# A change to a kernel

A Trainium2 kernel in Tile. Each change is traced through the code before it is run; then its result is given, and at the end why.

## The reference

~~~python
import numpy as np
def setup_inputs():
    batch, seq_len, d_model = (16, 2048, 256)
    return {'w': np.random.randn(d_model).astype(np.float32) * 0.1, 'u': np.random.randn(d_model).astype(np.float32), 'k': np.random.randn(batch, seq_len, d_model).astype(np.float32), 'v': np.random.randn(batch, seq_len, d_model).astype(np.float32)}
def reference(w: np.ndarray, u: np.ndarray, k: np.ndarray, v: np.ndarray) -> np.ndarray:
    batch, seq_len, d_model = k.shape
    output = np.zeros_like(v)
    for b in range(batch):
        aa = np.zeros(d_model, dtype=np.float32)
        bb = np.zeros(d_model, dtype=np.float32)
        pp = np.full(d_model, -1e+38, dtype=np.float32)
        for t in range(seq_len):
            kk = k[b, t, :].copy()
            vv = v[b, t, :].copy()
            ww = u + kk
            qq = np.maximum(pp, ww)
            e1 = np.exp(pp - qq)
            e2 = np.exp(ww - qq)
            output[b, t, :] = (e1 * aa + e2 * vv) / (e1 * bb + e2 + 1e-08)
            ww = pp - w + kk
            qq = np.maximum(ww, kk)
            e1 = np.exp(ww - qq)
            e2 = np.exp(kk - qq)
            aa = e1 * aa + e2 * vv
            bb = e1 * bb + e2
            pp = qq
    return output.astype(np.float32)
import numpy as _np_drawn
_drawn = setup_inputs
def setup_inputs():
    _np_drawn.random.seed(64133007)
    return _drawn()
~~~

## The kernel

This version passes the check below.

~~~python
from contextlib import ExitStack
import concourse.bass as bass
import concourse.tile as tile
from concourse import bass_utils, mybir
from concourse._compat import with_exitstack
F32 = mybir.dt.float32
F32R = mybir.dt.float32r
BF16 = mybir.dt.bfloat16
ALU = mybir.AluOpType
ACT = mybir.ActivationFunctionType
@with_exitstack
def kernel_body(
    ctx: ExitStack,
    tc: tile.TileContext,
    w: bass.AP,
    u: bass.AP,
    k: bass.AP,
    v: bass.AP,
    out: bass.AP,
):
    nc = tc.nc
    K = tc.keep_in_program_order
    PE, DVE, SC, POOL, SP = nc.tensor, nc.vector, nc.scalar, nc.gpsimd, nc.sync
    B, T, Dm = k.shape
    HS = 64
    TC = 2 * HS
    NST = T // TC
    D = 2 * Dm
    NP = 4 * NST
    RING = 12
    LAG = 10
    BYSP = 4
    EARLY = 10
    NK, NV, NVB, NRD, NOT = 8, 8, 2, 2, 3
    RS = 2.0 ** -20
    CAP = 54.0
    BIG = 1e30
    SLOT = 3.9
    LINK = 0.06
    consts = ctx.enter_context(tc.tile_pool(name="consts", bufs=1))
    kpool = ctx.enter_context(tc.tile_pool(name="kpool", bufs=NK))
    vpool = ctx.enter_context(tc.tile_pool(name="vpool", bufs=NV))
    vbpool = ctx.enter_context(tc.tile_pool(name="vbpool", bufs=NVB))
    rpool = ctx.enter_context(tc.tile_pool(name="rpool", bufs=NRD))
    opool = ctx.enter_context(tc.tile_pool(name="opool", bufs=NOT))
    small = ctx.enter_context(tc.tile_pool(name="small", bufs=2))
    psx = ctx.enter_context(tc.tile_pool(name="psx", bufs=1, space=bass.MemoryType.PSUM))
    psn = ctx.enter_context(tc.tile_pool(name="psn", bufs=1, space=bass.MemoryType.PSUM))
    pst = ctx.enter_context(tc.tile_pool(name="pst", bufs=1, space=bass.MemoryType.PSUM))
    pss = ctx.enter_context(tc.tile_pool(name="pss", bufs=1, space=bass.MemoryType.PSUM))
    GE, NE = ALU.is_ge, ALU.not_equal
    def select(ap, cmp, fill, base, cm, pattern):
        K(POOL.affine_select(out=ap, in_=ap, pattern=pattern, compare_op=cmp,
                             fill=fill, base=base, channel_multiplier=cm))
    def matrix(name, dt):
        return consts.tile([128, 128], dt, tag=name, name=name)
    def fill(ap, value):
        K(DVE.memset(ap.bitcast(F32) if ap.dtype == F32R else ap, value))
    def rows_of(x, n):
        c, p = divmod(n, 4)
        return x[4 * p:4 * p + 4, c * TC:(c + 1) * TC, :].rearrange("n t d -> t n d")
    KR, VR, VB = {}, {}, {}
    def load_k(n):
        if n < BYSP:
            KR[n] = vpool.tile([128, 4, Dm], F32, tag="vr", name="kf")
            K(SP.dma_start(out=KR[n], in_=rows_of(k, n)))
        else:
            KR[n] = kpool.tile([128, 4, Dm], F32R, tag="kr", name="kr")
            K(POOL.dma_start(out=KR[n], in_=rows_of(k, n)))
    def load_v(n):
        vr = vpool.tile([128, 4, Dm], F32, tag="vr", name="vr")
        K((SP if n < BYSP else POOL).dma_start(out=vr, in_=rows_of(v, n)))
        VR[n] = vr
    WU = consts.tile([128, 2, Dm], F32R, tag="WU", name="WU")
    def rows_wu(x, g0):
        K(POOL.dma_start(out=WU[g0::32, :, :], in_=bass.AP(
            tensor=x.tensor, offset=x.offset, ap=[[0, (128 - g0 + 31) // 32], [0, 2], list(x.ap[0])])))
    load_k(0)
    rows_wu(w, 0)
    rows_wu(u, 65)
    K(SC.preload_act_table_set("natural_log_exp_and_others"))
    Z = consts.tile([128, D], BF16, tag="Z", name="Z")
    K(DVE.memset(Z, 0.0))
    M1, I1 = matrix("M1", F32), matrix("I1", F32)
    K(DVE.memset(M1, -1.0))
    K(DVE.memset(I1, 0.0))
    idle = pss.tile([128, D], F32, tag="st", name="idle")
    for j in range(10):
        K(PE.matmul(idle, Z[:, 0:128], Z, start=True, stop=True, skip_group_check=True))
    select(M1, GE, 0.0, -1, -1, [[1, 128]])
    select(I1, NE, 1.0, 0, -1, [[1, 128]])
    COf = matrix("COf", F32)
    for h in range(2):
        K(POOL.iota(COf[HS * h:HS * h + HS, :], pattern=[[0, 2], [1, HS]], base=-HS // 2 - h, channel_multiplier=0,
                    allow_small_or_imprecise_dtypes=True))
    for g in (2, 3):
        select(COf, NE, 1.0, -32 * g - 1, 1, [[0, 128]])
    NLE, NLZ, CO = matrix("NLE", F32R), matrix("NLZ", F32R), matrix("CO", F32R)
    K(DVE.tensor_scalar(NLE, M1, 0.5, None, ALU.add))
    for h in range(2):
        fill(NLE[HS * h:HS * h + HS, HS * (1 - h):HS * (2 - h)], 0.0)
    K(DVE.tensor_tensor(NLZ, NLE, I1, ALU.add))
    K(DVE.tensor_copy(CO, COf))
    OH = consts.tile([128, 56], BF16, tag="OH", name="OH")
    fill(OH, 0.0)
    for h in range(2):
        fill(OH[HS * h:HS * h + HS, 22 + h:23 + h], 1.0)
        fill(OH[HS * h:HS * h + 1, 30 + h:31 + h], 1.0)
    Sel = consts.tile([128, 3, 2, 2, 4, 2], F32, tag="Sel", name="Sel")
    fill(Sel, 0.0)
    Lx = matrix("Lx", F32)
    K(POOL.tensor_scalar(Lx, M1, -1.0, None, ALU.mult))
    for h in range(2):
        select(Lx, NE, 1.0, -(HS * h + HS - 1), 1, [[0, 128]])
    SelM = Sel.rearrange("p a h x c i -> p (a h x c i)")
    def make_selector():
        for j, r in ((0, 64), (1, 0), (2, 8)):
            for h in range(2):
                select(Sel[:, j, h], NE, 1.0, -r - h, 1, [[-16, 2], [-2, 4], [-32, 2]])
    mats = {name: matrix(name, BF16) for name in ("Id", "IdN", "L", "LN")}
    def make_matrices():
        for h in range(2):
            fill(Lx[HS * h:HS * h + HS, HS * (1 - h):HS * (2 - h)], 0.0)
        for name, x, s in (("Id", I1, 1.0), ("IdN", I1, RS), ("L", Lx, 1.0), ("LN", Lx, RS)):
            K(DVE.tensor_single_scalar(mats[name], x, s, op=ALU.mult))
    EZR = consts.tile([128, 4, RING, 2, D], BF16, tag="EZR", name="EZR")
    def ez(n):
        return EZR[:, :, n % RING]
    X = psx.tile([128, 2, 2, D], F32, tag="X", name="X")
    def round_k(n):
        kr = kpool.tile([128, 4, Dm], F32R, tag="kr", name="kr")
        K(DVE.tensor_copy(kr, KR[n]))
        KR[n] = kr
    def logs(n, q, a):
        km = KR[n].rearrange("p (i n) d -> p i (n d)", i=2)
        for i in range(2):
            g = 32 * (2 * q + i)
            K(PE.matmul(X[:, a, i, :], CO[g:g + 1 + q, :], WU[g:g + 1 + q].rearrange("p n d -> p (n d)"),
                        start=True, stop=False, tile_position=(g, 0), skip_group_check=True))
        for i in range(2):
            K(PE.matmul(X[:, a, i, :], (NLE, NLZ)[q], km[:, i, :], start=False, stop=True, skip_group_check=True))
    def exps(n, q, a):
        K(SC.activation(ez(n)[:, q], X[:, a], ACT.Exp))
    def cast_v(n):
        vb = vbpool.tile([128, 4, Dm], BF16, tag="vb", name="vb")
        K((DVE if n < EARLY else POOL).tensor_copy(vb, VR.pop(n)))
        VB[n] = vb
    def times_v(n):
        vb = VB.pop(n).rearrange("p (i n) d -> p i (n d)", i=2)
        K(DVE.tensor_mul(ez(n)[:, 2:4], ez(n)[:, 0:2], vb.unsqueeze(1).broadcast_to([128, 2, 2, D])))
    AS, D1, L1, A0, FR, BC, A2 = range(7)
    U_of = [consts.tile([128, 7, 32, 3], F32, tag=f"U{j}", name=f"U{j}") for j in range(2)]
    G_of = [consts.tile([128, 3, 32, 3], F32, tag=f"G{j}", name=f"G{j}") for j in range(2)]
    TB_of = [consts.tile([128, 2, 32, 3], F32, tag=f"TB{j}", name=f"TB{j}") for j in range(2)]
    CB_of = [consts.tile([128, 4, 128], BF16, tag=f"CB{j}", name=f"CB{j}") for j in range(2)]
    AB = consts.tile([128, 2, 32, 3], F32, tag="AB", name="AB")
    st = {}
    def state_start():
        for j in range(2):
            K(POOL.memset(CB_of[j], 0.0))
            K(POOL.memset(U_of[j][:, FR, :, 0:1], -BIG))
            K(POOL.memset(G_of[j][:, :, :, 0:1], 0.0))
        K(POOL.memset(U_of[0][:, D1, :, 0:1], -100.0))
        K(POOL.memset(U_of[0][:, L1, :, 0:1], 0.0))
        K(POOL.memset(TB_of[0][:, :, :, 0:1], 0.0))
    def sums(n):
        c, p = divmod(n, 4)
        if p == 0:
            st[c, "tot"] = pst.tile([128, 256], F32, tag="tot", name="tot")
        t = st[c, "tot"]
        for x in range(2):
            s = 22 - 16 * x - 2 * p
            for j in range(4):
                q, i = divmod(j, 2)
                K(PE.matmul(t[32 * j:32 * j + 32, :], OH[:, s:s + 32], ez(n)[:, 2 * q, i, 256 * x:256 * x + 256],
                            start=p == 0 and x == 0, stop=p == 3 and x == 1,
                            tile_position=(0, 32 * j), skip_group_check=True))
    def copy_sums(c):
        ts = small.tile([128, 256], F32, tag="ts", name="ts")
        K(DVE.tensor_copy(ts, st.pop((c, "tot"))))
        st[c, "ts"] = ts
    def turn(c):
        TS = pss.tile([128, 6, 2, 2, 8], F32, tag="st", name="TS")
        ts = st.pop((c, "ts"))
        for b in range(2):
            K(PE.matmul(TS[:, :, :, b, :], ts[:, 128 * b:128 * b + 128], SelM, start=True, stop=True,
                        skip_group_check=True))
        st[c, "TSp"] = TS
    def copy_turn(c):
        TS = small.tile([128, 6, 32], F32, tag="TS", name="TS")
        K(DVE.tensor_copy(TS, st.pop((c, "TSp")).rearrange("p a x b m -> p a (x b m)")))
        st[c, "TS"] = TS
    def state_logs(c):
        K(SC.activation(U_of[c % 2][:, D1:D1 + 2, :, 1:3],
                        st[c, "TS"][:, 2:6, :].rearrange("p (a h) x -> p a x h", a=2), ACT.Ln))
    def state_frames(c):
        U = U_of[c % 2]
        K(DVE.tensor_tensor(U[:, FR, :, 1:3], U[:, L1, :, 0:2], U[:, L1, :, 1:3], ALU.add))
        flat = [U[:, j].rearrange("p x h -> p (x h)") for j in (AS, FR, D1)]
        K(DVE.tensor_tensor_scan(flat[0], flat[1], flat[2], 0.0, ALU.add, ALU.max))
    def state_offsets(c):
        U = U_of[c % 2]
        K(DVE.tensor_tensor(U[:, BC, :, 1:3], U[:, AS, :, 0:2], U[:, FR, :, 1:3], ALU.add))
        K(DVE.tensor_tensor(U[:, A0, :, 1:3], U[:, AS, :, 1:3], U[:, BC, :, 1:3], ALU.subtract))
        K(DVE.tensor_scalar(U[:, A2, :, 1:3], U[:, BC, :, 1:3], -1.0, -CAP, ALU.mult, ALU.max))
    def state_next(c):
        K(DVE.tensor_copy(U_of[(c + 1) % 2][:, D1:D1 + 2, :, 0], U_of[c % 2][:, AS:L1 + 1:2, :, 2]))
    def state_weights(c):
        K(SC.activation(G_of[c % 2][:, :, :, 1:3], U_of[c % 2][:, 0:7:3, :, 1:3], ACT.Exp, scale=-1.0))
    def state_chain(c):
        G, TB, TS = G_of[c % 2], TB_of[c % 2], st.pop((c, "TS"))
        K(DVE.tensor_mul(TB[:, :, :, 1:3], TS[:, 0:4, :].rearrange("p (a h) x -> p a x h", a=2),
                         G[:, 0, :, 1:3].unsqueeze(1).broadcast_to([128, 2, 32, 2])))
        for a in range(2):
            K(DVE.tensor_tensor_scan(AB[:, a].rearrange("p x h -> p (x h)"), G[:, 1].rearrange("p x h -> p (x h)"),
                                     TB[:, a].rearrange("p x h -> p (x h)"), 0.0, ALU.mult, ALU.add))
    def state_spread(c):
        CB, G = CB_of[c % 2], G_of[c % 2]
        K(DVE.tensor_mul(bass.AP(tensor=CB.tensor, offset=CB.offset, ap=[list(CB.ap[0]), [64, 2], [32, 2], [129, 4], [4, 8]]),
                         AB[:, :, :, 0:2].rearrange("p a (b m) h -> p a h b m", b=4),
                         G[:, 2, :, 1:3].rearrange("p (b m) h -> p h b m", b=4).unsqueeze(1).broadcast_to([128, 2, 2, 4, 8])))
    def state_keep(c):
        K(DVE.tensor_copy(TB_of[(c + 1) % 2][:, :, :, 0], AB[:, :, :, 2]))
    def turn_back(c):
        CT = pss.tile([128, 128], F32, tag="st", name="CT")
        for b in range(4):
            K(PE.matmul(CT, CB_of[c % 2][:, b, :], mats["Id"], start=b == 0, stop=b == 3, skip_group_check=True))
        st[c, "CT"] = CT
    def copy_back(c):
        cb = small.tile([128, 128], BF16, tag="cb", name="cb")
        K(DVE.tensor_copy(cb, st.pop((c, "CT"))))
        st[c, "cb"] = cb
    def inject(c):
        cb = st.pop((c, "cb"))
        r0 = 4 * c % RING
        for q in (1, 0):
            for h in range(2):
                r, x = HS * h + HS - 1, 32 * (2 * q + h)
                K(SP.dma_start(
                    out=EZR[r:r + 1, 2 * (1 - q), r0:r0 + 4, :, :].rearrange("o p i (b x) -> o (p i b) x", b=4),
                    in_=cb[x:x + 32, :]))
    RD, NUM, OT = {}, {}, {}
    def apply(out_tile, n, names, q0):
        for s in range(2):
            for i in range(2):
                for h in range(2):
                    r, o = HS * h, HS * ((h + i) % 2)
                    K(PE.matmul(out_tile[o:o + HS, i, :], mats[names[s]][r:r + HS, r:r + HS],
                                ez(n)[r:r + HS, q0 + s, i, :], start=s == 0, stop=s == 1,
                                tile_position=(r, o), skip_group_check=True))
    def den(n, a):
        apply(X[:, a], n, ("L", "Id"), 0)
    def log_den(n, a):
        rd = rpool.tile([128, 2, D], F32, tag="rd", name="rd")
        K(SC.activation(rd, X[:, a], ACT.Ln, scale=RS))
        RD[n] = rd
    def inverse(n):
        K(SC.activation(RD[n], RD[n], ACT.Exp, scale=-1.0))
    def num(n):
        NUM[n] = psn.tile([128, 2, D], F32, tag="num", name="num")
        apply(NUM[n], n, ("LN", "IdN"), 2)
    def mult(n):
        o = opool.tile([128, 4, Dm], F32, tag="ot", name="ot")
        K(DVE.tensor_mul(o.rearrange("p (i n) d -> p i (n d)", i=2), NUM.pop(n), RD.pop(n)))
        OT[n] = o
    def store(n):
        c, p = divmod(n, 4)
        o = OT.pop(n)
        K(SP.dma_start(out=out[4 * p:4 * p + 2, c * TC:(c + 1) * TC, :].rearrange("n t d -> t n d"), in_=o[:, 0:2, :]))
        for h in range(2):
            t0 = c * TC + HS * (1 - h)
            K(SP.dma_start(out=out[4 * p + 2:4 * p + 4, t0:t0 + HS, :].rearrange("n t d -> t n d"),
                           in_=o[HS * h:HS * h + HS, 2:4, :]))
    ops = {}
    def step(name, eng, cost, fn, args=(), after=(), behind=(), due=0.0, port=False, take=None, give=(), move=None):
        ops[name] = dict(eng=eng, cost=cost, fn=fn, args=args, after=after, behind=behind, due=due, port=port,
                         take=take, give=give, move=move)
    for n in range(NP):
        c = n // 4
        t = SLOT * n
        e = LAG * SLOT
        last = SLOT * (4 * c + 3)
        early = n < BYSP
        q = "SP" if early else "POOL"
        qc = 0.6 if early else 0.85
        if n:
            step(("LK", n), q, qc, load_k, (n,), behind=[("LK", n - 1)], due=t - 14 * SLOT, take=("V", -1 - n) if early else ("K", n), move=0.524)
            step(("LV", n), q, qc, load_v, (n,), behind=[("LV", n - 1)], due=t - 9 * SLOT, take=("V", n), move=0.524)
        else:
            step(("LK", n), "-", 0.0, None, take=("V", -1 - n), move=0.524)
            step(("LV", n), q, qc, load_v, (n,), take=("V", n), move=0.524)
        if early:
            step(("RK", n), "DVE", 0.7, round_k, (n,), [("LK", n)], due=t - 2 * SLOT, port=True, take=("K", n),
                 give=[("V", -1 - n)])
        src = ("RK", n) if early else ("LK", n)
        for j in range(2):
            step(("L", j, n), "PE", 0.8, logs, (n, j), [src], [("L", 1 - j, n - 1 + j)], t - 1.5 * SLOT, take=("X", (j, n)),
                 give=[("K", n)] if j else [])
            step(("X", j, n), "ACT", 0.94, exps, (n, j), [("L", j, n), ("NUM", n - RING), ("S", n - RING)],
                 [("X", 1 - j, n - 1 + j)], t, give=[("X", (j, n))])
        step(("CV", n), "DVE" if n < EARLY else "POOL", 0.7 if n < EARLY else 1.05, cast_v, (n,), [("LV", n)],
             [("CV", n - 1)], t, True, ("VB", n), [("V", n)])
        step(("TV", n), "DVE", 1.25, times_v, (n,), [("X", 1, n), ("CV", n)], [("TV", n - 1)], t + 2 * SLOT, True,
             None, [("VB", n)])
        step(("S", n), "PE", 0.32, sums, (n,), [("TV", n)] + ([("CS", c - 1)] if n % 4 == 0 else []), [("S", n - 1)],
             t + 3 * SLOT)
        if n % 4 == 3:
            chain = (("CS", "DVE", 0.40, copy_sums, ("S", n)), ("TU", "PE", 0.60, turn, ("CS", c), ("BK", c - 1)),
                     ("CT", "DVE", 0.33, copy_turn, ("TU", c)), ("SL", "ACT", 0.30, state_logs, ("CT", c)),
                     ("FR", "DVE", 0.55, state_frames, ("SL", c), ("SN", c - 1)),
                     ("OF", "DVE", 0.50, state_offsets, ("FR", c)), ("SW", "ACT", 0.35, state_weights, ("OF", c)),
                     ("CH", "DVE", 0.95, state_chain, ("SW", c), ("KP", c - 1)),
                     ("SS", "DVE", 0.43, state_spread, ("CH", c)), ("TK", "PE", 0.35, turn_back, ("SS", c)),
                     ("BK", "DVE", 0.29, copy_back, ("TK", c)))
            for name, eng, cost, fn, *after in chain:
                step((name, c), eng, cost, fn, (c,), after, due=last + 1)
            step(("IN", c), "SP", 2.4, inject, (c,), [("BK", c)], due=last - 9, move=0.0)
            if c + 1 < NST:
                step(("SN", c), "DVE", 0.20, state_next, (c,), [("OF", c)], due=last + 2 * SLOT)
                step(("KP", c), "DVE", 0.20, state_keep, (c,), [("CH", c)], due=last + 2 * SLOT)
        step(("DEN", n), "PE", 0.55, den, (n,), [("IN", c)], [("DEN", n - 1)], t + e, take=("X", ("d", n)))
        step(("LN", n), "ACT", 0.95, log_den, (n,), [("DEN", n)], [("INV", n - 1)], t + e, take=("RD", n),
             give=[("X", ("d", n))])
        step(("INV", n), "ACT", 0.95, inverse, (n,), [("LN", n)], due=t + e)
        step(("NUM", n), "PE", 0.55, num, (n,), [("IN", c), ("TV", n)], [("NUM", n - 1)], t + e + 1, take=("N", n))
        step(("MUL", n), "DVE", 1.26, mult, (n,), [("NUM", n), ("INV", n)], [("MUL", n - 1)], t + e + 2, take=("OT", n),
             give=[("N", n), ("RD", n)])
        step(("ST", n), "SP", 1.6, store, (n,), [("MUL", n)], due=t + e + 4, move=0.524)
        step(("SD", n), "-", 0.0, None, after=[("ST", n)], give=[("OT", n)])
    step("sel", "POOL", 3.6, make_selector, due=0)
    step("start", "POOL", 1.6, state_start, due=1)
    step("mats", "DVE", 1.3, make_matrices, due=6 * SLOT)
    for name in ops:
        if name[0] == "TU":
            ops[name]["after"].append("sel")
        elif name[0] in ("SL", "FR"):
            ops[name]["after"].append("start")
        elif name[0] in ("DEN", "NUM", "TK"):
            ops[name]["after"].append("mats")
    free = {"K": NK, "V": NV, "X": 2, "N": 1, "RD": NRD, "OT": NOT, "VB": NVB}
    free = {x: [(0.0, j) for j in range(m)] for x, m in free.items()}
    at = {"POOL": 3.5, "SP": 1.3, "ACT": 5.0, "DVE": 4.5, "PE": 5.6, "-": 0.0}
    need, users = {}, {}
    for name, o in ops.items():
        o["after"] = [(x, 1) for x in o["after"] if x in ops] + [(x, 0) for x in o["behind"] if x in ops]
        need[name] = len(o["after"])
        for x, kind in o["after"]:
            users.setdefault(x, []).append((name, kind))
    ready = {name: 0.0 for name in ops if not need[name]}
    held, port, hbm, out_end = {}, 0.0, 0.0, 0.0
    while ready:
        best = {}
        for name, t in ready.items():
            o = ops[name]
            t = max(t, at[o["eng"]], port if o["port"] else 0.0)
            if o["take"]:
                if not free[o["take"][0]]:
                    continue
                t = max(t, min(free[o["take"][0]])[0])
            best.setdefault(o["eng"], []).append((t, o["due"], name))
        pick = []
        for eng, some in best.items():
            t0 = min(some, key=lambda x: x[0])[0]
            pick.append(min((x for x in some if x[0] <= t0 + 0.2), key=lambda x: x[1]))
        t, _, name = min(pick, key=lambda x: x[:2])
        o = ops[name]
        del ready[name]
        end = t + o["cost"]
        if o["eng"] != "-":
            at[o["eng"]] = end
        if o["port"]:
            port = end
        args = list(o["args"])
        if o["take"]:
            buf = min(free[o["take"][0]])
            free[o["take"][0]].remove(buf)
            held[o["take"]] = buf[1]
            if o["take"][0] == "X":
                args.append(buf[1])
        elif o["give"] and o["give"][0][0] == "X":
            args.append(held[o["give"][0]])
        if name[0] == "LN":
            args.append(held["X", ("d", name[1])])
        done = end + LINK
        if o["move"] is not None:
            rate = 0.35 if end < 36 else 0.40
            if name[0] == "ST":
                out_end = max(out_end, end + 0.3) + o["move"] / rate * (2 if hbm > end else 1)
                hbm += o["move"] / rate
                done = out_end + 1.6
            else:
                hbm = max(hbm, end + 0.3) + o["move"] / rate
                done = max(end + 1.9, hbm + 1.6 if o["move"] else 0.0)
        for x in o["give"]:
            free[x[0]].append((done, held.pop(x)))
        if o["fn"]:
            o["fn"](*args)
        for x, kind in users.get(name, ()):
            need[x] -= 1
            ops[x]["when"] = max(ops[x].get("when", 0.0), done if kind else end)
            if not need[x]:
                ready[x] = ops[x]["when"]
    assert not any(need.values())
_INS = ['w', 'u', 'k', 'v']
_OUTS = [((16, 2048, 256), 'float32')]
def kernel(**inputs):
    import numpy as _np
    import concourse.bacc as _bacc
    import concourse.tile as _tile
    from concourse import mybir as _mybir
    from concourse.bass_utils import run_bass_kernel_spmd as _run
    nc = _bacc.Bacc("TRN2", target_bir_lowering=False, num_devices=1)
    arrays, args = {}, []
    for name in _INS:
        a = _np.ascontiguousarray(inputs[name])
        if a.dtype.kind in "iu":
            a = a.astype(_np.int64)
        arrays[f"in_{name}_dram"] = a
        args.append(nc.dram_tensor(f"in_{name}_dram", a.shape, _mybir.dt.from_np(a.dtype), kind="ExternalInput").ap())
    for i, (shape, dtype) in enumerate(_OUTS):
        dt = _mybir.dt.from_np(_np.dtype(dtype))
        args.append(nc.dram_tensor(f"out_{i}_dram", shape, dt, kind="ExternalOutput").ap())
    with _tile.TileContext(nc) as tc:
        kernel_body(tc, *args)
    r = _run(nc, [arrays], core_ids=[0])
    got = tuple(r.results[0][f"out_{i}_dram"] for i in range(len(_OUTS)))
    return got[0]
~~~

## The check

Each version is built for the chip and then run in the instruction-level simulator with its race detector on. The run must end, and the outputs must be finite and agree with the reference within bounds. A version can fail by a data race, a semaphore race, a deadlock, NaN or inf, wrong values, a read of memory that it has not written, or a refusal by the build. The simulator fills memory that was never written with NaN and refuses most reads of bytes that still belong to an earlier tile. Tile gives a tile its slot at its first write; tiles of one tag take their slots in the order in which the code first writes them, while other ready work may be reordered; a deadlock over slots is found when the kernel is built.

## Change 1, to the kernel above

~~~diff
--- before.py
+++ after.py
@@ -37,6 +37,7 @@
     BIG = 1e30
     SLOT = 3.9
     LINK = 0.06
+    SPARE = 0.25
     consts = ctx.enter_context(tc.tile_pool(name="consts", bufs=1))
     kpool = ctx.enter_context(tc.tile_pool(name="kpool", bufs=NK))
     vpool = ctx.enter_context(tc.tile_pool(name="vpool", bufs=NV))
@@ -84,9 +85,12 @@
     M1, I1 = matrix("M1", F32), matrix("I1", F32)
     K(DVE.memset(M1, -1.0))
     K(DVE.memset(I1, 0.0))
-    idle = pss.tile([128, D], F32, tag="st", name="idle")
-    for j in range(10):
-        K(PE.matmul(idle, Z[:, 0:128], Z, start=True, stop=True, skip_group_check=True))
+    TOT = pst.tile([128, 256], F32, tag="tot", name="TOT")
+    TURN = pss.tile([128, 512], F32, tag="turn", name="TURN")
+    def zeros(m):
+        for j in range(m):
+            K(PE.matmul(TURN[:, 320:512], Z[:, 0:128], Z[:, 0:192], start=True, stop=True, skip_group_check=True))
+    zeros(26)
     select(M1, GE, 0.0, -1, -1, [[1, 128]])
     select(I1, NE, 1.0, 0, -1, [[1, 128]])
     COf = matrix("COf", F32)
@@ -165,9 +169,7 @@
         K(POOL.memset(TB_of[0][:, :, :, 0:1], 0.0))
     def sums(n):
         c, p = divmod(n, 4)
-        if p == 0:
-            st[c, "tot"] = pst.tile([128, 256], F32, tag="tot", name="tot")
-        t = st[c, "tot"]
+        t = TOT
         for x in range(2):
             s = 22 - 16 * x - 2 * p
             for j in range(4):
@@ -177,10 +179,10 @@
                             tile_position=(0, 32 * j), skip_group_check=True))
     def copy_sums(c):
         ts = small.tile([128, 256], F32, tag="ts", name="ts")
-        K(DVE.tensor_copy(ts, st.pop((c, "tot"))))
+        K(DVE.tensor_copy(ts, TOT))
         st[c, "ts"] = ts
     def turn(c):
-        TS = pss.tile([128, 6, 2, 2, 8], F32, tag="st", name="TS")
+        TS = TURN[:, 0:192].rearrange("p (a x b m) -> p a x b m", a=6, x=2, b=2)
         ts = st.pop((c, "ts"))
         for b in range(2):
             K(PE.matmul(TS[:, :, :, b, :], ts[:, 128 * b:128 * b + 128], SelM, start=True, stop=True,
@@ -222,7 +224,7 @@
     def state_keep(c):
         K(DVE.tensor_copy(TB_of[(c + 1) % 2][:, :, :, 0], AB[:, :, :, 2]))
     def turn_back(c):
-        CT = pss.tile([128, 128], F32, tag="st", name="CT")
+        CT = TURN[:, 192:320]
         for b in range(4):
             K(PE.matmul(CT, CB_of[c % 2][:, b, :], mats["Id"], start=b == 0, stop=b == 3, skip_group_check=True))
         st[c, "CT"] = CT
@@ -347,6 +349,7 @@
         for x, kind in o["after"]:
             users.setdefault(x, []).append((name, kind))
     ready = {name: 0.0 for name in ops if not need[name]}
+    pe = at["PE"]
     held, port, hbm, out_end = {}, 0.0, 0.0, 0.0
     while ready:
         best = {}
@@ -370,6 +373,9 @@
             at[o["eng"]] = end
         if o["port"]:
             port = end
+        if o["eng"] == "PE":
+            zeros(int((t - pe - SPARE) / 0.085) if t > pe + SPARE else 0)
+            pe = end
         args = list(o["args"])
         if o["take"]:
             buf = min(free[o["take"][0]])
~~~

### Trace

1. The hunks in order.
- `SPARE = 0.25`: a Python constant.
- `idle` and its 10 matmuls go. `TOT` (pool `pst`, tag "tot", [128,256] fp32) and `TURN` (pool `pss`, tag "turn", [128,512] fp32) are allocated once. `zeros(m)` issues m matmuls into `TURN[:, 320:512]`, and `zeros(26)` runs at the start.
- `sums` writes `TOT` instead of one tile per chunk.
- `copy_sums` reads `TOT`. `turn` writes `TURN[:, 0:192]`.
- `turn_back` writes `TURN[:, 192:320]`.
- `pe = at["PE"]`: Python only.
- Before the function of each PE step, a count of `zeros` matmuls fills the modelled gap.

2. PSUM space. `X` is 2·2·512 fp32 = 8 KiB, 4 banks. `num` is 2·512 fp32, 2 banks. `TOT` is 1 KiB, padded to 1 bank. `TURN` is 512·4 = 2048 bytes, exactly 1 bank. Tag "st" has no tile left, since `idle`, `TS` and `CT` all moved. The total is 8 of 8 banks, so it fits.

3. Operands of `zeros`. The stationary operand is `Z[:, 0:128]` bf16 and the moving operand is `Z[:, 0:192]` bf16. The output is 128 partitions × 192 fp32 columns (320..511, bytes 1280..2047), inside one bank. `Z` is written by `K(DVE.memset(Z, 0.0))` before `zeros(26)`. The count is `int(...)` of a positive number when `t > pe + SPARE`, and 0 otherwise. All legal.

4. Shapes of the views. 6·2·2·8 = 192, so m = 8, as in the old tile. `TS[:, :, :, b, :]` addresses 6·2·8 = 96 columns, and `SelM` has 3·2·2·4·2 = 96. For b = 0 the columns are 0..7, 16..23, …, 176..183; b = 1 fills the others. `copy_turn` merges `(x b m)` into 32 contiguous columns. `CT` is 128 columns, matching `mats["Id"]`. The ranges 0:192, 192:320 and 320:512 are disjoint.

5. Is any column of `TURN` read before it is written? `copy_turn` reads 0:192 after both matmuls of `turn`, through `("CT", ..., ("TU", c))`. `copy_back` reads 192:320 after `turn_back`, whose b = 0 matmul has `start=True` and writes all 128 columns on 128 partitions. Columns 320:512 have no reader. No NaN is read.

6. Can a `zeros` matmul break an open accumulation group? The Trainium skill, page "PSUM — Partial Sum Buffer", states that a first matmul clears the written-bits of its whole 2 KiB bank on the quadrants it writes, keeps the data, and makes a later accumulating matmul overwrite. `zeros` has `start=True` on all four quadrants of the `TURN` bank, so one landing between b = 0 and b = 3 of `turn_back` would lose the partial sum. In the code, `zeros(...)` is called before `o["fn"](*args)`, and `turn_back` issues its four matmuls in one call. Each is wrapped in `K = tc.keep_in_program_order`. All of them also write the same bank of one tile, and the same page states that matmuls start and complete in program order. For chunk 0, chunk 7 and chunk 15 the PE stream reads zeros…, TK b0, b1, b2, b3, then the zeros of the next PE step. The group stays whole.

7. `turn` uses `start=True, stop=True` on both matmuls. The b = 1 matmul clears the bits of b = 0's columns, and nothing accumulates onto them afterwards. Zeros issued between `turn` and `copy_turn` clear bits only and write columns 320:512, so `TS` keeps its data. The same holds for `CT` between `turn_back` and `copy_back`.

8. The group in `TOT` spans four calls, `sums(4c)` to `sums(4c+3)`, and zeros fall between them. `TOT` lies in pool `pst` and `TURN` in `pss`; both are live throughout, so they hold different banks, and the clear covers only the bank of the output. For c = 1, n = 4 has p = 0, and at x = 0 each j = 0..3 starts on its own quadrant 32j. That clears the bits left by chunk 0 and overwrites columns 0:256. The groups of `logs` and `apply` are each issued in one call and sit in the `X` and `num` banks. None is touched.

9. Overwrite of `TOT` before it is read. The old slot release of tag "tot" is gone. The step `("S", n)` has `[("CS", c - 1)] if n % 4 == 0`, so `copy_sums(c-1)` is traced before `sums(4c)`: CS 0 before S 4, CS 7 before S 32, CS 14 before S 60. `("CS", ..., ("S", n))` with n = 4c+3 puts the read after the last write, and `behind=[("S", n - 1)]` chains the four calls. Tile derives the read-after-write and write-after-read waits from that traced order on one tile.

10. Overwrite inside `TURN`. The tag "st" releases are gone too. `("TU", c)` follows `("BK", c - 1)`, which ends the chain TU, CT, SL, FR, OF, SW, CH, SS, TK, BK of chunk c−1. So `copy_turn(c-1)` and `copy_back(c-1)` are both traced before `turn(c)`. `turn_back(c)` follows `("SS", c)`, which lies after CT c and so after TU c. Every reader precedes the next writer of its columns.

11. Bank collision. Between TU c and the end of CT c, the next PE step, for example an `L` or `DEN`, may be preceded by zeros. These write columns 320:512 of the bank that VectorE is reading at 0:192. The PSUM page of the Trainium skill warns that two engines on one bank and quadrant collide even at disjoint columns. What orders them? Both accesses are slices of the single tile `TURN`, which occupies one bank. Tile tracks overlap by bank within a tensor and serializes a same-bank pair on two engines. A zeros matmul traced after `copy_turn` waits for the copy, and `copy_turn` waits for zeros traced before it. The code uses no critical section and no manual semaphore. `skip_group_check=True` by its name concerns the accumulation-group check. The pair is ordered, at the cost of PE stalls.

12. Row tiles. `zeros`, `turn` and `turn_back` all use K = 128 with no `tile_position`, so no two different row tiles write the `TURN` bank. The tiled matmuls next to them, in `logs`, `sums` and `apply`, write other banks.

13. Deadlock. The new waits run from later-traced instructions to earlier-traced ones, and `K` holds each engine in traced order, so they form no cycle. Two rotating PSUM tags became permanent tiles, which removes slot waits. The variable `pe` feeds only the zeros count; `at`, `free` and `done` are unchanged, so the order of steps is the one already in the kernel.

14. Weighing. No arithmetic on real data changes, space fits exactly, and no unwritten byte is read. The riskiest new access is the zeros write into the bank that `copy_turn` and `copy_back` read. It is closed by `TURN = pss.tile([128, 512], F32, tag="turn", name="TURN")`, which makes all three ranges one tensor under bank-level tracking. The second risk, the bit clear, is closed by the `zeros` call standing before `o["fn"](*args)`. A bank conflict remains the residual possibility, but the forecast is a pass.

Verdict before the run: it passes the check (chance of passing: 82 in 100).

### Result

The version passed the check. It also gave the right result on a Trainium2 chip.

## Why change 1 passed

A near version produced NaN or inf:

~~~text
NonfiniteError: dt.float32@TS_397_set+64:[[192, 128], [64, 2], [1, 32], [32, 2]]_acted has 12288 nonfinite elements, 75%
~~~

From that version to this one:

~~~diff
--- before.py
+++ after.py
@@ -86,9 +86,10 @@
     K(DVE.memset(M1, -1.0))
     K(DVE.memset(I1, 0.0))
-    TOT = pst.tile([128, 2, 256], F32, tag="tot", name="TOT")
+    TOT = pst.tile([128, 256], F32, tag="tot", name="TOT")
+    TURN = pss.tile([128, 512], F32, tag="turn", name="TURN")
     def zeros(m):
         for j in range(m):
-            K(PE.matmul(TOT[:, 1, :], Z[:, 0:128], Z[:, 0:256], start=True, stop=True, skip_group_check=True))
-    zeros(20)
+            K(PE.matmul(TURN[:, 320:512], Z[:, 0:128], Z[:, 0:192], start=True, stop=True, skip_group_check=True))
+    zeros(26)
     select(M1, GE, 0.0, -1, -1, [[1, 128]])
     select(I1, NE, 1.0, 0, -1, [[1, 128]])
@@ -169,5 +170,5 @@
     def sums(n):
         c, p = divmod(n, 4)
-        t = TOT[:, 0, :]
+        t = TOT
         for x in range(2):
             s = 22 - 16 * x - 2 * p
@@ -179,8 +180,8 @@
     def copy_sums(c):
         ts = small.tile([128, 256], F32, tag="ts", name="ts")
-        K(DVE.tensor_copy(ts, TOT[:, 0, :]))
+        K(DVE.tensor_copy(ts, TOT))
         st[c, "ts"] = ts
     def turn(c):
-        TS = pss.tile([128, 6, 2, 2, 8], F32, tag="st", name="TS")
+        TS = TURN[:, 0:192].rearrange("p (a x b m) -> p a x b m", a=6, x=2, b=2)
         ts = st.pop((c, "ts"))
         for b in range(2):
@@ -224,5 +225,5 @@
         K(DVE.tensor_copy(TB_of[(c + 1) % 2][:, :, :, 0], AB[:, :, :, 2]))
     def turn_back(c):
-        CT = pss.tile([128, 128], F32, tag="st", name="CT")
+        CT = TURN[:, 192:320]
         for b in range(4):
             K(PE.matmul(CT, CB_of[c % 2][:, b, :], mats["Id"], start=b == 0, stop=b == 3, skip_group_check=True))
@@ -374,5 +375,5 @@
             port = end
         if o["eng"] == "PE":
-            zeros(int((t - pe - SPARE) / 0.11) if t > pe + SPARE else 0)
+            zeros(int((t - pe - SPARE) / 0.085) if t > pe + SPARE else 0)
             pe = end
         args = list(o["args"])
~~~

The filler `zeros` matmuls run with `start=True`. The Trainium skill, page "PSUM — Partial Sum Buffer", states the deciding rule: such a matmul clears the written-bits of its whole 2 KiB bank on the quadrants it writes, and the next accumulating matmul overwrites. The exposed group is `sums`, open over four calls (`start=p == 0 and x == 0`, `stop=p == 3 and x == 1`), with `zeros` free to land between them. It holds because `zeros` writes `TURN[:, 320:512]` in `pss` while `TOT` has its own bank in `pst`.

The near version wrote `TOT[:, 1, :]` and summed into `TOT[:, 0, :]`: 2·256·4 = 2048 bytes, one bank. Each p fills rows 16x+2p+h and 8+16x+2p+h of a quadrant and contributes zero elsewhere, so an overwrite zeroes the totals of earlier p.

The message's pattern matches the `ACT.Ln` input in `state_logs`, `st[c, "TS"][:, 2:6, :]`: offset 2·32 = 64, and 128·2·32·2 = 16384 elements, of which 12288 is 75%. That fits three of four p zeroed and Ln of 0 being nonfinite, which is what a filler anywhere between the `sums` calls for p = 2 and p = 3 gives; the message does not name the matmul. By the same rule a chip would also lose these sums (not run).

The trace in hindsight. Step 8 decided it: it saw that the `TOT` group spans four calls with fillers between them, and closed it on `pst` and `pss` holding different banks. Step 14 ranked the bank collision first and closed the bit clear only by call order, leaving out step 8's bank separation, which is what the near version broke. Steps 6 and 13 rested on the unprinted behaviour of `keep_in_program_order`; step 11 rested on the builder's bank tracking and guessed the meaning of `skip_group_check` "by its name". The pass shows no data race in this build. Nothing printed says that the race detector checks bank collisions at disjoint columns, so the evidence on step 11's doubt is the chip run, which gave the right result.

To carry over. When filler matmuls with `start=True` are added between PE steps, find every accumulation group that stays open across steps and check that the filler's output is not in that group's 2 KiB bank on the same quadrants. Disjoint columns of the bank do not protect the group.
